# A change to a kernel

A Trainium2 kernel in raw Bass. Each change is traced through the code before it is run; then its result is given, and at the end why.

## The inputs

From the reference program:

~~~python
D_MODEL = 1024
BATCH = 1
SEQ = 256
DEPTH = 2
MLSTM_INNER = 2 * D_MODEL
MLSTM_HEADS = 4
MLSTM_HEAD_DIM = MLSTM_INNER // MLSTM_HEADS
MLSTM_CONV = 4
QKV_BLOCK = 4
MLSTM_CHUNK = 128
S5_GROUP = 16
S5_GROUPS = D_MODEL // S5_GROUP
S5_STATE = 64
S5_CHUNK = 128
DT_MIN = 0.001
DT_MAX = 0.1
D_FF = 2816
N_EXPERTS = 8
TOP_K = 2
N_EVEN = (DEPTH + 1) // 2
N_ODD = DEPTH // 2
DEEPNORM_ALPHA = (2 * DEPTH) ** 0.25
DEEPNORM_BETA = (8 * DEPTH) ** -0.25
LN_EPS = 1e-5
GRID_W = 64
CTX_LEN = 256
N_MIXERS = 3
EPS = 1e-6
ROPE_BASE = 10000.0
Q_BLOCK = 128
N_MOD = 6
MLA_HEADS = 8
MLA_NOPE = 128
MLA_ROPE = 64
MLA_V = 128
MLA_Q_RANK = 384
MLA_KV_RANK = 256
HG_HEADS = 8
HG_DK = D_MODEL // HG_HEADS
HG_DV = D_MODEL // HG_HEADS
HG_CHUNK = 64
DF_HEADS = 8
DF_DQK = D_MODEL // (2 * DF_HEADS)
DF_DV = 2 * DF_DQK
D_FF_2 = -(-(8 * D_MODEL) // (3 * 256)) * 256
N_MLA = (DEPTH + N_MIXERS - 1) // N_MIXERS
N_HG = (DEPTH + N_MIXERS - 2) // N_MIXERS
N_DF = DEPTH // N_MIXERS
def setup_inputs(seed=0):
    out = dict(first_inputs(seed))
    for name, value in second_inputs(seed + 1).items():
        if name != "x":
            out[name + "_2"] = value
    return out
def setup_inputs(seed=0):
    import zlib
    import numpy as np
    out = dict(_drawn_inputs(seed))
    spreads = {}
    factors = {'ada_b': 3.279,
     'ln_mix_g': 2.729,
     'ln_mix_b': 2.83,
     'ln_ffn_g': 2.924,
     'ln_ffn_b': 2.824,
     'mlstm_conv_b': 6.962,
     'mlstm_norm_w': 8.0,
     'mlstm_skip': 8.0,
     's5_lambda_re': 64.0,
     's5_lambda_im': 40.512,
     's5_b_re': 64.0,
     's5_b_im': 64.0,
     's5_c_re': 46.016,
     's5_c_im': 64.0,
     's5_log_dt': 55.424,
     's5_b_glu': 6.132,
     'norm1_w_2': 7.053,
     'norm2_w_2': 6.452,
     'mla_q_norm_w_2': 8.0,
     'mla_kv_norm_w_2': 8.0,
     'mla_qn_w_2': 8.0,
     'mla_qr_w_2': 8.0,
     'mla_kn_w_2': 8.0,
     'mla_kr_w_2': 8.0,
     'hg_o_norm_w_2': 27.082}
    for name, (base, spread) in spreads.items():
        noise = np.random.default_rng([zlib.crc32(name.encode()), seed]).standard_normal(out[name].shape)
        drawn = base * np.exp(spread * noise) if base else spread * noise
        out[name] = jnp.asarray(drawn.astype(out[name].dtype))
    for name, factor in factors.items():
        out[name] = (out[name] * factor).astype(out[name].dtype)
    return out
~~~

## The kernel

This version passes the check below. Parts that the changes do not touch are left out, as marked.

~~~python
from contextlib import ExitStack
import numpy as np
import concourse.bass as bass
from concourse import mybir
P = 128
F32 = mybir.dt.float32
ALU = mybir.AluOpType
ACT = mybir.ActivationFunctionType
AX = mybir.AxisListType
D = 1024
T = 256
DC = D // P
# ... lines 13 to 18 left out
DH = DI // NH
HC = DH // P
CONV = 4
FF = 2816
FC = FF // P
FSTEPS = FC // 2
NE = 8
SLOTS = 96
# ... lines 27 to 30 left out
AH = 8
# ... lines 32 to 34 left out
RING = 6
SLOT = 2048
NB = 4
# ... lines 38 to 40 left out
def shape_constants():
    p = np.arange(P)
    parts = {}
    def put(name, a):
        full = np.zeros((P, a.shape[1]), np.float32)
# ... lines 46 to 56 left out
    put("before", np.tile((np.arange(NE)[None] < np.arange(NE)[:, None]).reshape(1, -1), (P, 1)))
# ... lines 58 to 79 left out
    where, at = {}, 0
# ... lines 81 to 97 left out
def expert_tiles():
    order, late = [], None
# ... lines 100 to 143 left out
TILES = [("ada_a", 12), ("m_in", 16), ("ada_b", 36), ("m_out", 8), ("ffn0", 3 * FSTEPS), ("ada_c", 48), ("glu", 8),
         ("moe", 3 * FSTEPS * NE), ("mla_in", 3), ("mla_uq", 3), ("mla_ukv", 2), ("mla_o", 4),
         ("ffn2", 34), ("hg_z", 8), ("hg_q", 4), ("hg_i", 4), ("hg_g", 4), ("hg_o", 4),
         ("ffn3", 3 * FSTEPS)]
JOBS = [("params", 5), ("xT", 4), ("m_fold", 4), ("m_in", 16), ("m_qk", 16), ("m_fsel", 1),
        ("m_v", 8), ("m_cT", 1), ("m_rows", NH), ("m_head", 4 * NH),
# ... lines 150 to 156 stand in the diff
    _, cols = shape_constants()
    tile_of, job_of = reserve(TILES), reserve(JOBS)
    with ExitStack() as ctx:
        signals = {}
        def S(name):
            if name not in signals:
                signals[name] = ctx.enter_context(nc.semaphore(name))
            return signals[name]
        def sb(name, shape, scope=ctx):
            return scope.enter_context(nc.sbuf_tensor(name, shape, F32))
        loaded = [S(f"slot_loaded{i}") for i in range(RING)]
        tile_begun = S("tile_begun")
        bank_full = [S(f"bank_full{i}") for i in range(NB)]
        bank_out = [S(f"bank_out{i}") for i in range(NB)]
        psum = ctx.enter_context(nc.psum_tensor("psum", [P, 8, BANK], F32))
        ring = sb("ring", [P, RING, SLOT])
# ... lines 173 to 176 left out
        mod = sb("mod", [P, 4, 48, 2])
# ... lines 178 to 193 left out
        def val(base, it, inc):
            return base if it is None else it * inc + base
        more_loads = {tile_of["moe"] + n: 3 if two_experts(q) else 1
                      for n, (kind, q, _) in enumerate(EXPERT_TILES) if kind == "gate_up"}
        def wait_tile(pe, t, it=None, per=0):
            more = sum(n for m, n in more_loads.items() if m <= t and m % RING == t % RING)
            pe.wait_ge(loaded[t % RING], val(16 * (t // RING + 1 + more), it, 16 * (per // RING)))
        def wait_free(pe, j, it=None, per=0):
            if it is not None or j // NB > 0:
                pe.wait_ge(bank_out[j % NB], val(j // NB, it, per // NB))
        def wait_full(eng, j, it=None, per=0):
            eng.wait_ge(bank_full[j % NB], val(j // NB + 1, it, per // NB))
        def full(ins, j):
            ins.then_inc(bank_full[j % NB], 1)
        def out_of(ins, j):
            ins.then_inc(bank_out[j % NB], 1)
        def wait_out(eng, j, it=None, per=0):
            eng.wait_ge(bank_out[j % NB], val(j // NB + 1, it, per // NB))
        def bank(j):
            return psum[:, j % NB, :]
        def repeat(eng, n, g, body):
            whole = n // g
            if whole >= 2:
                with eng.Fori(0, whole) as it:
                    for j in range(g):
                        body(it, j)
                rest = whole * g
            else:
                rest = 0
            for j in range(rest, n):
                body(None, j)
        def after_two(eng, n, g, body):
            whole = (n - 2) // g
# ... lines 227 to 271 left out
        act_in = sb("act_in", [P, DC, T])
# ... lines 273 to 275 left out
        work = ExitStack()
# ... lines 277 to 283 left out
        order_ = sb("order", [P, 2, P], first)
# ... lines 285 to 306 left out
        work = ExitStack()
# ... lines 308 to 331 left out
        work = ExitStack()
# ... lines 333 to 357 left out
        T2 = 2 * T
        a2 = sb("a2", [P, DC, T2], second)
        ctxT = sb("ctxT", [P, DC, T], second)
        norm_gain = sb("norm_gain", [P, DC, 2], second)
        halves = (xT, ctxT)
        work = ExitStack()
# ... lines 364 to 377 left out
        oT = a2
# ... lines 379 to 381 left out
        mla_job = {key: job_of["mla_seq"] + n for n, key in enumerate(MLA_SEQ)}
# ... lines 383 to 385 left out
        def item_of(m):
            kind, h, n = MLA_ITEMS[m]
            rows = ROPE if kind in ("qr", "kr") else P
            weight = {"cq": "mla_q_norm_w_2", "ckv": "mla_kv_norm_w_2", "kr": "mla_kr_w_2", "qn": "mla_qn_w_2",
                      "qr": "mla_qr_w_2", "kn": "mla_kn_w_2"}[kind]
            slots = {"cq": (0, 1, 2), "ckv": (0, 1), "kr": (2,)}.get(kind, (m % 3,))
# ... lines 392 to 400 stand in the diff
        itok = sb("itok", [P, 4, D], work)
# ... lines 402 to 408 stand in the diff
        qh, gsil = act_in, act_in
        inverse_o = small[:, 8:24]
        state = kf
        N_LEV = len(LEVELS) + 2
        def span(tensor, offset, dims):
            return bass.AP(tensor, offset, [[tensor.shape[1] * tensor.shape[2] * tensor.shape[3], P]] + dims)
        def queries(h, a, b):
            at = h * T + a * P
            return span(ework2, at, [[2 * b, P // (2 * b)], [AH * T + b, 2], [1, b]])
        def att_blocks(g, cross):
            s, t = (1, 0) if cross else (0, 0)
            at = s * AH * T2 + 2 * g * T2 + T + t
            return span(lf, at, [[T2, 2], [(-1 if cross else 1) * AH * T2 + P, 2], [1, P]])
# ... lines 422 to 432 left out
        def _(sp):
            def load(t, width, shape, src, it=None, per=0):
                if it is not None or t >= RING:
                    sp.wait_ge(tile_begun, val(t - RING + 2, it, per))
                dst = ring[:, t % RING, 0:width]
                for pattern, dims in shape:
                    dst = dst.rearrange(pattern, **dims)
                sp.dma_start(dst, src).then_inc(loaded[t % RING], 16)
# ... lines 441 to 446 left out
            def ada(t0, mat, n0, tiles):
                def body(it, j):
                    s = step_of(it, j // 2, 3)
                    load_cols(t0 + j, mat, s * BANK + n0, BANK, k0=4 * (j % 2), kc=4, it=it, per=6)
# ... lines 451 to 455 left out
            def ffn(t0, gate, up, down, steps=FSTEPS):
# ... lines 457 to 462 left out
                def body(it, j):
                    s = step_of(it, j, 2)
                    t = t0 + 2 + 3 * j
                    pair(t, s + 1, it)
                    load_rows(t + 2, down, s * 256, it=it, per=6)
                repeat(sp, steps - 1, 2, body)
                load_rows(t0 + 3 * steps - 1, down, (steps - 1) * 256)
            def stage_prep():
                sp.dma_start(cst[:], const[:, 0:cst.shape[1]]).then_inc(S("params_in"), 16)
                sp.wait_ge(S("prow_zero"), 1)
                for dst, src in prow_dmas:
                    sp.dma_start(dst, src).then_inc(S("params_in"), 16)
# ... lines 475 to 482 left out
            def stage_mlstm():
                t0 = tile_of["m_in"]
# ... lines 485 to 488 left out
                t0 = tile_of["m_out"]
# ... lines 490 to 494 left out
            def stage_s5():
# ... lines 496 to 499 left out
                t0, glu = tile_of["glu"], w["s5_w_glu"][0]
# ... lines 501 to 503 left out
            def stage_moe():
                w13, down = w["moe_w13"][0], w["moe_w2"][0]
                def gate_up_part(t, dst, q, i, g0, n):
                    e, c = chunk_at(q, g0)
                    src = w13[e, 2 * i * P:2 * (i + 1) * P].rearrange("(k p) (u n) -> p k u n", p=P, u=2)
                    for u in range(2):
                        sp.dma_start(dst[:, :, u, g0 * P:(g0 + n) * P], src[:, :, u, c * P:(c + n) * P]
                                     ).then_inc(loaded[t % RING], 16)
                for n, (kind, q, i) in enumerate(EXPERT_TILES):
# ... lines 513 to 517 left out
                    sp.wait_ge(tile_begun, t - RING + 2)
                    dst = ring[:, t % RING].rearrange("p (k u n) -> p k u n", k=2, u=2)
# ... lines 520 to 539 left out
            def stage_ffn2():
                t0 = tile_of["ffn2"]
                def body(it, j):
                    s = step_of(it, j, 3)
                    load_cols(t0 + 2 * j, w["ffn_w1_2"][0], s * 256, 256, it=it, per=6)
                    load_cols(t0 + 2 * j + 1, w["ffn_w3_2"][0], s * 256, 256, it=it, per=6)
# ... lines 546 to 552 left out
                    load_cols(tile_of["hg_z"] + i, mat, D + 256 * i, 256)
                for i in range(4):
                    load_cols(tile_of["hg_q"] + i, mat, 256 * i, 256)
                for i in range(4):
                    load_cols(tile_of["hg_i"] + i, mat, 3 * D + 256 * i, 256)
# ... lines 558 to 582 left out
        def _(pe):
# ... lines 584 to 683 left out
                def down(t, i, last_step=False):
                    wait_tile(pe, t)
                    wait_out(pe, step_job(name, i) + 1)
                    for n in range(DC):
                        for k in range(2):
                            last = pe.matmul(psum[:, NB + n // 2, (n % 2) * T:(n % 2 + 1) * T],
                                             ring[:, t % RING, k * D + n * P:k * D + (n + 1) * P],
                                             hid[:, i % 2, k], start=i == 0 and k == 0 and n % 2 == 0,
                                             stop=last_step and k == 1,
                                             skip_group_check=True)
                            if n == 0 and k == 0:
                                last.then_inc(tile_begun, 1)
                        if last_step and n % 2:
                            last.then_inc(S(f"{name}_sum"), 1)
                    if not last_step:
                        last.then_inc(S(f"{name}_down"), 1)
# ... lines 700 to 902 left out
            def stage_moe():
# ... lines 904 to 949 left out
                    def gate_up(t, q, i):
                        wait_tile(pe, t)
                        tile = ring[:, t % RING].rearrange("p (k u n) -> p k u n", k=2, u=2)
                        for r in range(3):
                            for k in range(2):
                                for g in range(4):
                                    at = chunk_at(q, g)[0] * SLOTS + 32 * r
                                    last = pe.matmul(psum[32 * g:32 * g + 32, r, 0:2 * P].rearrange("p (u n) -> p u n", u=2),
                                                     xe[:, 2 * i + k, at:at + 32], tile[:, k, :, g * P:(g + 1) * P],
                                                     start=i == 0 and k == 0, stop=i == 3 and k == 1, skip_group_check=True)
                                    if (r, k, g) == (0, 0, 0):
                                        last.then_inc(tile_begun, 1)
                            if i == 3:
                                last.then_inc(S("moe_round_full"), 1)
# ... lines 964 to 968 left out
                    def down(t, q, i):
                        wait_tile(pe, t)
                        pe.wait_ge(S("moe_hidden_turned"), q + 1)
                        for g in (2 * i, 2 * i + 1):
                            e, c = chunk_at(q, g)
                            if c == 0:
                                pe.wait_ge(*((S("moe_y_out"), e) if e else (S("scatterT_out"), 4)))
                            for r in range(3):
                                for b in range(4):
                                    a = (g % 2) * D + b * T
                                    last = pe.matmul(psum[32 * b:32 * b + 32, DOWN + r // 2, (r % 2) * T:(r % 2 + 1) * T],
                                                     q_hidT[:, q % 2, r, 32 * g:32 * g + 32], ring[:, t % RING, a:a + T],
                                                     start=c == 0 and r != 1, stop=c == FC - 1, skip_group_check=True)
                                    if (g % 2, r, b) == (0, 0, 0):
                                        last.then_inc(tile_begun, 1)
                            if c == FC - 1:
                                last.then_inc(S("moe_y_full"), 1)
# ... lines 986 to 1017 left out
                def all_tokens():
# ... lines 1019 to 1033 left out
                    for n, (kind, q, i) in enumerate(EXPERT_TILES):
                        t = tile_of["moe"] + n
                        wait_tile(pe, t)
                        if kind == "gate_up":
# ... lines 1038 to 1040 left out
                            for k in range(2):
                                for u in range(2):
                                    for g in range(4):
# ... lines 1044 to 1046 left out
                                        if (k, u, g) == (0, 0, 0):
                                            last.then_inc(tile_begun, 1)
                            if i == 3:
                                last.then_inc(S("all_full"), 1)
                        else:
                            pe.wait_ge(S("all_hidden"), q + 1)
                            for k in range(2):
                                for m in range(DC):
                                    last = pe.matmul(psum[:, NB + m // 2, (m % 2) * T:(m % 2 + 1) * T],
                                                     ring[:, t % RING, k * D + m * P:k * D + (m + 1) * P],
                                                     all_hid[:, q % 2, 2 * i + k], start=False, stop=False,
                                                     skip_group_check=True)
                                    if k == 0 and m == 0:
                                        last.then_inc(tile_begun, 1)
# ... lines 1061 to 1072 left out
            def mm_wide(j, t, col0, rows, src, kc, width, first, before=None):
                wait_free(pe, j)
                for k in range(kc):
                    if before is not None:
                        before(k)
                    at = k * width + col0
                    last = pe.matmul(bank(j)[0:rows], ring[:, t % RING, at:at + rows], src(k), start=k == 0, stop=k == kc - 1)
                    if first and k == 0:
                        last.then_inc(tile_begun, 1)
                full(last, j)
            def rms2(i, src, n=4, between=None):
# ... lines 1084 to 1091 left out
            def both_ready(i):
                def wait(k):
                    pe.wait_ge(S("a2_lat_ready"), 8 * i + k + 1)
                    pe.wait_ge(S("a2_ctx_ready"), 8 * i + k + 1)
                return wait
            def stage_mla():
                rms2(0, rms_sq)
                for key in MLA_SEQ:
# ... lines 1100 to 1110 left out
                    name, h, n, rows, dst, weight, slots = item_of(m)
# ... lines 1112 to 1144 left out
                for kind, h, k in ATTN_SEQ:
# ... lines 1146 to 1162 left out
                    else:
# ... lines 1164 to 1169 left out
                        for s in range(2):
                            last = pe.matmul(psum[:, HEAD_OUT, T:T2], vtok[:, 2 + s, h * P:(h + 1) * P], probTs[h % 2][:, 4 + s],
# ... lines 1172 to 1174 left out
                for i in range(8):
                    t = tile_of["mla_o"] + i // 2
                    if i % 2 == 0:
                        wait_tile(pe, t)
# ... lines 1179 to 1217 stand in the diff
                    t = tile_of["hg_z"] + i // 2
                    if i % 2 == 0:
                        wait_tile(pe, t)
                    mm_wide(job_of["hg_z"] + i, t, P * (i % 2), P, lambda k: a2[:, k], DC, 256, i % 2 == 0,
                            both_ready(2) if i == 0 else None)
                for i in range(4):
                    mm_pair(tile_of["hg_q"] + i, job_of["hg_q"] + i, lambda k: a2[:, k, 0:T])
                def values(i):
                    t, j = tile_of["hg_i"] + i // 2, job_of["hg_i"] + i
# ... lines 1227 to 1229 left out
                    for a in range(2):
                        tok = (2 * (i % 2) + a) * P
                        for k in range(DC):
                            last = pe.matmul(bank(j)[:, a * T:(a + 1) * T], a2[:, k, tok:tok + P],
                                             ring[:, t % RING, k * 256:(k + 1) * 256], start=k == 0, stop=k == DC - 1)
                            if i % 2 == 0 and a == 0 and k == 0:
                                last.then_inc(tile_begun, 1)
# ... lines 1237 to 1239 left out
                def level(lev):
                    pe.wait_ge(S("ek_ready"), lev + 1)
                    if lev == 0:
                        wait_out(pe, job_of["hg_q"] + 3)
# ... lines 1244 to 1271 left out
                wait_out(pe, job_of["hg_i"] + 7)
# ... lines 1273 to 1286 left out
                for h in range(AH):
# ... lines 1288 to 1291 left out
                    for d in range(2):
                        last = pe.matmul(o, state[:, d, h, T:T + P], (qf, qb)[d][:, h], start=False, stop=d == 1,
                                         skip_group_check=True)
# ... lines 1295 to 1316 left out
            def stage_ffn3():
                rms2(3, rms_sq3, 2)
                ffn("ffn3", FSTEPS, lambda k: pe.wait_ge(S("a2_lat_ready"), 24 + k + 1))
# ... lines 1320 to 1336 left out
        def _(act):
# ... lines 1338 to 1353 left out
            def silu_steps(name, steps, between=None, before_last=None):
                sil = ffn_bufs[name][1]
                def body(it, i):
                    j = step_job(name, i)
                    wait_full(act, j, it, 4)
                    if it is not None or i >= 2:
                        wait_out(act, step_job(name, i - 2) + 1, it, 4)
                    out_of(act.activation(sil[:, i % 2].rearrange("p a t -> p (a t)"), bank(j), ACT.Silu), j)
# ... lines 1362 to 1495 left out
            def stage_moe():
# ... lines 1497 to 1502 left out
                def few_tokens():
                    for g in range(16):
                        act.wait_ge(S("gathered"), g + 1)
                        act.activation(xe[:, g // 2, (g % 2) * 4 * SLOTS:(g % 2 + 1) * 4 * SLOTS],
                                       psum[:, g % 4, 0:4 * SLOTS], ACT.Copy).then_inc(S("gathered_out"), 1)
# ... lines 1508 to 1532 left out
                    for q in range(QUADS):
                        for r in range(3):
                            act.wait_ge(S("moe_round_full"), 3 * q + r + 1)
                            act.activation(q_sil[:, r], psum[:, r, 0:P], ACT.Silu).then_inc(S("moe_silu"), 1)
# ... lines 1537 to 1542 left out
                def all_tokens():
                    for q in range(QUADS):
                        act.wait_ge(S("all_full"), q + 1)
                        act.activation(all_sil, psum[:, 0:4, 0:T], ACT.Silu).then_inc(S("all_silu"), 1)
# ... lines 1547 to 1558 left out
            def rms2(i, dst, ready, halves_in, n=4):
# ... lines 1560 to 1567 left out
            def rms2_ctx(i, m, shift):
                for c in range(DC):
                    act.wait_ge(S("a2_ctx_scaled"), 4 * i + c // 2 + 1)
                    act.activation(a2[:, c, T:T2], a2[:, c, T:T2], ACT.Identity, bias=mod[:, m, shift + c, 1:2],
                                   scale=norm_gain[:, c, 1:2]).then_inc(S("a2_ctx_ready"), 1)
            def stage_mla():
                rms2(0, rms_sq, lambda c: act.wait_ge(S("x2_ready"), c // 2 + 1), (0,))
# ... lines 1575 to 1582 left out
                for kind, m, c in MLA_SEQ:
# ... lines 1584 to 1587 left out
                    elif kind == "P":
                        name, h, n, rows, dst, weight, slots = item_of(m)
# ... lines 1590 to 1593 left out
                        at = c if n > 1 else h
# ... lines 1595 to 1600 left out
                for kind, h, k in ATTN_SEQ:
                    if kind == "S":
                        act.wait_ge(S("max_ready"), 3 * h + k + 1)
                        for a in range(1 if k < 2 else 2):
                            n = T2 if k < 2 else T
                            at = 2 * k + a
                            last = act.activation(prob[:, h % 2, k, a * n:(a + 1) * n], score_bank(h, k)[:, a * n:(a + 1) * n],
                                                  ACT.Exp, bias=smax[:, h % 2, at:at + 1], scale=ATT_SCALE,
                                                  accum_out=smax[:, h % 2, 8 + at:9 + at])
                        last.then_inc(S("prob_exp"), 1)
                    elif kind == "T":
                        act.wait_ge(S("probT_full"), 3 * h + k + 1)
                        src = psum[:, P_TURNED]
                        if k < 2:
                            dst, src = probTs[h % 2][:, 0:4, k * P:(k + 1) * P], src.rearrange("p (s t) -> p s t", t=P)
                        else:
                            dst = probTs[h % 2][:, 4:6].rearrange("p s (a t) -> p a s t", a=2)
                            src = src.rearrange("p (a s t) -> p a s t", a=2, s=2)
                        act.activation(dst, src, ACT.Copy).then_inc(S("probT_out"), 1)
                    else:
                        act.wait_ge(S("head_full"), h + 1)
                        act.activation(oT[:, h], psum[:, HEAD_OUT], ACT.Copy).then_inc(S("head_out"), 1)
# ... lines 1623 to 1644 stand in the diff
                act.wait_ge(S("lb_logits_ready"), 1)
                act.activation(lbs[:, 0], lbs[:, 0], ACT.Sigmoid).then_inc(S("lb_ready"), 1)
                for i in range(16):
                    j = job_of["hg_z"] + i
# ... lines 1649 to 1652 left out
                for i in range(4):
                    j = job_of["hg_q"] + i
                    wait_full(act, j)
                    out_of(act.activation(qh[:, 2 * i:2 * i + 2], bank(j).rearrange("p (a t) -> p a t", a=2), ACT.Copy), j)
# ... lines 1657 to 1666 left out
                def keys(lev):
# ... lines 1668 to 1673 left out
                    act.activation(hi_half(ek, b), hi_half(kf[:, 1, :, 0:T], b), ACT.Copy).then_inc(S("ek_ready"), 1)
# ... lines 1675 to 1691 left out
            def stage_ffn3():
                rms2(3, rms_sq3, lambda c: wait_out(act, job_of["hg_o"] + c // 2), (0,), 2)
# ... lines 1694 to 1711 left out
        def _(dve):
# ... lines 1713 to 1767 left out
            def hidden_steps(name, steps, between=None):
                hid, sil = ffn_bufs[name]
                def body(it, i):
                    j = step_job(name, i) + 1
                    wait_out(dve, j - 1, it, 4)
                    wait_full(dve, j, it, 4)
                    if it is not None or i >= 2:
                        dve.wait_ge(S(f"{name}_down"), val(i - 1, it, 2))
                    up = bank(j).rearrange("p (a t) -> p a t", a=2)
                    out_of(dve.tensor_tensor(hid[:, i % 2], sil[:, i % 2], up, ALU.mult), j)
# ... lines 1778 to 2151 left out
            def rms2(i, m, norm, shift, dst):
# ... lines 2153 to 2170 left out
            def stage_mla():
                rms2(0, 2, "norm1_w_20", 0, [a2[:, :, 0:T], a2[:, :, T:T2]])
                for kind, m, c in MLA_SEQ:
                    if kind != "S":
                        continue
                    name, h, n, rows, dst, weight, slots = item_of(m)
# ... lines 2177 to 2217 left out
            def residual2(j0, m, gate):
                for c in range(DC):
                    j = j0 + c
                    wait_full(dve, j)
                    for k in range(2):
                        last = dve.scalar_tensor_tensor(halves[k][:, c], bank(j)[:, k * T:(k + 1) * T],
# ... lines 2224 to 2246 stand in the diff
                                  ).then_inc(S("lb_logits_ready"), 1)
                dve.wait_ge(S("lb_ready"), 1)
                dve.tensor_scalar(lbs[:, 1], lbs[:, 0], -1.0, 1.0, ALU.mult, ALU.add)
                dve.drain()
                for d in range(2):
                    for h in range(AH):
                        i = d * AH + h
                        wait_out(dve, job_of["hg_z"] + i)
# ... lines 2255 to 2267 left out
                wait_out(dve, job_of["hg_q"] + 3)
                dve.tensor_tensor(qf, qh[:], f, ALU.mult).then_inc(S("qf_ready"), 1)
                def att_out(lev):
                    for g in range(4):
                        dve.wait_ge(S("att_full"), 4 * lev + g + 1)
                        src = psum[:, NB + g].rearrange("p (h a t) -> p h a t", h=2, a=2)
                        dst = att_blocks(g, lev == N_LEV - 1)
# ... lines 2275 to 2322 left out
            def stage_ffn3():
                rms2(3, 3, "norm2_w_21", 24, [act_in[:]])
                hidden_steps("ffn3", FSTEPS)
                for c in range(DC):
                    if c % 2 == 0:
                        dve.wait_ge(S("ffn3_sum"), c // 2 + 1)
                    dve.scalar_tensor_tensor(xT[:, c], psum[:, NB + c // 2, (c % 2) * T:(c % 2 + 1) * T],
                                             mod[:, 3, 40 + c, 0:1], xT[:, c], ALU.mult, ALU.add).then_inc(S("x_final"), 1)
# ... lines 2331 to 2341 left out
        def _(pool):
# ... lines 2343 to 2414 left out
            with pool.Fori(1, DC) as c:
                for i in range(4):
                    turn_back(c, i)
            for kind, m, c in MLA_SEQ:
                if kind == "S":
                    name, h, n, rows, dst, weight, slots = item_of(m)
                    st = nstat[0:rows, m % 2]
                    pool.wait_ge(S("nrstd_ready"), m + 1)
                    for k in range(n):
                        d = dst[0:rows, k if n > 1 else h]
                        pool.tensor_tensor(d, d, st, ALU.mult)
                    pool.drain()
                    for k in range(n):
# ... lines 2428 to 2433 stand in the diff
            pool.tensor_tensor(qb, qh[:], f, ALU.mult).then_inc(S("qb_ready"), 1)
            for lev in range(1, N_LEV):
                b = LEVELS[lev - 1] if lev < N_LEV - 1 else P
                shape = [P, AH, T // (2 * b), b]
                f_lo, f_hi = lo_half(f, b)[:, :, :, 0:1], hi_half(f, b)[:, :, :, 0:1]
                if lev < N_LEV - 1:
                    pool.wait_ge(S("ek_ready"), lev + 1)
                    pool.drain()
                    pool.tensor_tensor(hi_half(k, b), hi_half(k, b), f_lo.broadcast_to(shape), ALU.mult
# ... lines 2443 to 2445 left out
                pool.tensor_tensor(lo_half(qb, b), lo_half(qb, b), f_hi.broadcast_to(shape), ALU.mult
# ... lines 2447 to 2468 left out
~~~

## The check

Each version is built for the chip and then run in the instruction-level simulator with its race detector on. The run must end, and the outputs must be finite and agree with the reference within bounds. A version can fail by a data race, a semaphore race, a deadlock, NaN or inf, wrong values, a read of memory that it has not written, or a refusal by the build. The simulator fills memory that was never written with NaN and refuses most reads of bytes that still belong to an earlier tile.

## Change 1, to the kernel above

~~~diff
--- before.py
+++ after.py
@@ -150,7 +150,7 @@
         ("m_out", 4), ("ln0", 4), ("ffn0", 2 * FSTEPS - 2), ("s_bT", 4), ("ffn0_last", 2), ("s_cT", 4), ("ln1", 4),
         ("s_pair", NPAIR), ("glu", 8), ("ln2", 4), ("router", 1), ("u_tok", 4), ("places", 1), ("ctxT", 4), ("ln3", 4), ("rms0", 3),
         ("mla_seq", len(MLA_SEQ)), ("rope", AH + 1), ("mla_o", 8), ("rms1", 3),
-        ("ffn2", 4 * FSTEPS), ("rms2", 3), ("hg_z", 16), ("hg_q", 4), ("hg_i", 8), ("hg_g0", 1),
+        ("rms2", 3), ("hg_z", 16), ("hg_q", 4), ("hg_i", 8), ("hg_g0", 1),
         ("hg_g1", 1), ("hg_wk", 8), ("hg_g2", 1), ("hg_state", 4), ("hg_g3", 1), ("hg_sums", 1), ("hg_spread", 4), ("hg_o", 4), ("rms3", 3),
         ("ffn3", 2 * FSTEPS - 2), ("ffn3_last", 2), ("outT", 4)]
 def build_program(nc, w, const, out):
@@ -392,9 +392,42 @@
             return kind, h, n, rows, mla_buf[kind], weight, slots
         work = ExitStack()
         hid2 = sb("hid2", [P, FC, T2], work)
-        sil2 = sb("sil2", [P, 2, T2], work)
+        x_rows = sb("x_rows", [P, 16, T], work)
+        w_sums = sb("w_sums", [P, 2, 4, 4 * P], work)
+        hid_diff = sb("hid_diff", [P, FC // 2, T], work)
+        quads = sb("quads", [P, 2, 4 * T], work)
+        with_sixth = sb("with_sixth", [P, T], work)
+        with_two = sb("with_two", [P, 2, T], work)
         work.close()
         rms_sq2 = hid2[:, 0:DC]
+        x_sums, first_prod = x_rows[:, 0:12].rearrange("p (i k) t -> p i k t", k=4), x_rows[:, 14:16]
+        rms_sq_hg = x_rows.rearrange("p r t -> p (r t)").rearrange("p (c t) -> p c t", t=T2)
+        N_GATE_UP = 2 * FSTEPS
+        a2_flat = a2.rearrange("p c t -> p (c t)")
+        hid_t2 = a2_flat[:, 0:FC // 2 * T].rearrange("p (k t) -> p k t", t=T)
+        hid_t4_tail = a2_flat[:, FC // 2 * T:FC // 2 * T + 3 * T].rearrange("p (k t) -> p k t", t=T)
+        def hid_t4(k):
+            return act_in[:, k] if k < 8 else hid_t4_tail[:, k - 8]
+        PRODUCT_AT = {1: (0, 0), 2: (0, 1), 5: (1, 0), 7: (1, 1), 3: (2, 0), 4: (2, 1), 6: (3, 0)}
+        def product_bank(side, m):
+            b, half = PRODUCT_AT[m]
+            return psum[:, 4 * side + b, half * T:(half + 1) * T]
+        def two_products(side, b):
+            return psum[:, 4 * side + b].rearrange("p (m t) -> p m t", t=T)
+        def weight_quarters(n):
+            tile = ring[:, (tile_of["ffn2"] + n) % RING]
+            if n < N_GATE_UP:
+                v = tile.rearrange("p (e k f s) -> p e k f s", e=2, k=4, f=2)
+                return {(f, e): v[:, e, :, f] for f in range(2) for e in range(2)}
+            kp = 2 if (n - N_GATE_UP) % 6 < 5 else 1
+            v = tile[:, 0:kp * 1024].rearrange("p (k e q f s) -> p k e q f s", k=kp, e=2, q=2, f=2)
+            return {(f, e): v[:, :, e, :, f] for f in range(2) for e in range(2)}
+        def weight_sums(n):
+            w4 = w_sums[:, n % 2]
+            if n < N_GATE_UP:
+                return [w4[:, i].rearrange("p (k s) -> p k s", s=P) for i in range(4)]
+            kp = 2 if (n - N_GATE_UP) % 6 < 5 else 1
+            return [w4[:, i, 0:kp * 256].rearrange("p (k q s) -> p k q s", k=kp, q=2) for i in range(4)]
         work = ExitStack()
         lf = sb("lf", [P, 2, AH, T2], work)
         kf = sb("kf", [P, 2, AH, T2], work)
@@ -402,7 +435,6 @@
         ework2 = sb("ework2", [P, 2, AH, T], work)
         lbs = sb("lbs", [P, 3, 16], work)
         work.close()
-        rms_sq_hg = itok.rearrange("p a d -> p (a d)").rearrange("p (c t) -> p c t", t=T2)
         ework = a2.rearrange("p c t -> p (c t)").rearrange("p (k h t) -> p k h t", k=2, h=AH)
         qb, qf = ework2[:, 0], ework2[:, 1]
         ek = ctxT
@@ -1179,39 +1211,73 @@
                     mm_wide(job_of["mla_o"] + i, t, P * (i % 2), P, lambda k: oT[:, k], DC, 256, i % 2 == 0)
             def stage_ffn2():
                 rms2(1, rms_sq2)
-                t0, j0 = tile_of["ffn2"], job_of["ffn2"]
+                t0 = tile_of["ffn2"]
                 for k in range(DC):
                     both_ready(1)(k)
-                def body(it, i):
-                    for half in range(2):
-                        t = t0 + 2 * i + half
-                        wait_tile(pe, t, it, 6)
-                        for n in range(2):
-                            j = j0 + 4 * i + 2 * half + n
-                            wait_free(pe, j, it, 12)
-                            for k in range(DC):
-                                last = pe.matmul(bank(j), ring[:, t % RING, k * 256 + n * P:k * 256 + (n + 1) * P],
-                                                 a2[:, k], start=k == 0, stop=k == DC - 1)
-                                if n == 0 and k == 0:
-                                    last.then_inc(tile_begun, 1)
-                            full(last, j)
-                repeat(pe, FSTEPS, 3, body)
-                for i in range(12):
-                    t, k0 = t0 + 22 + i, 4 * (i % 6)
-                    wait_tile(pe, t)
-                    if i == 0:
-                        wait_out(pe, j0 + 4 * FSTEPS - 1)
-                    if i == 6:
-                        pe.wait_ge(S("x_mid_ready"), 4)
-                    kc = min(4, FC - k0)
-                    order = [(n, k) for n in range(4) for k in range(kc)] if i % 6 == 5 else [(n, k) for k in range(kc) for n in range(4)]
-                    for n, k in order:
-                        last = pe.matmul(psum[:, NB + n], ring[:, t % RING, k * 512 + n * P:k * 512 + (n + 1) * P],
-                                         hid2[:, k0 + k], start=k0 + k == 0, stop=k0 + k == FC - 1)
-                        if n == 0 and k == 0:
-                            last.then_inc(tile_begun, 1)
-                        if k0 + k == FC - 1:
-                            last.then_inc(S("ffn2_sum"), 1)
+                def gate_up(n):
+                    wait_tile(pe, t0 + n)
+                    if n >= 2:
+                        pe.wait_ge(S("quads_out"), n - 1)
+                    quarter, sums, side = weight_quarters(n), weight_sums(n), n % 2
+                    operands = {1: (quarter[0, 0], lambda k: a2[:, k, 0:T]),
+                                2: (quarter[0, 1], lambda k: a2[:, 4 + k, 0:T]),
+                                3: (sums[3], lambda k: a2[:, 4 + k, T:T2]),
+                                5: (sums[0], lambda k: x_sums[:, 0, k]),
+                                6: (sums[1], lambda k: x_sums[:, 1, k]),
+                                7: (sums[2], lambda k: a2[:, k, T:T2]),
+                                4: (quarter[1, 1], lambda k: x_sums[:, 2, k])}
+                    for m, (held, moving) in operands.items():
+                        if m == 3:
+                            pe.wait_ge(S("w_sums_ready"), n + 1)
+                        if n == 0 and m in (5, 6, 7, 4):
+                            pe.wait_ge(S("x_sums_ready"), {5: 1, 6: 2, 7: 3, 4: 4}[m])
+                        for k in range(4):
+                            last = pe.matmul(product_bank(side, m), held[:, k], moving(k), start=k == 0, stop=k == 3)
+                            if m == 1 and k == 0:
+                                last.then_inc(tile_begun, 1)
+                        if m == 2:
+                            last.then_inc(S("first_full"), 1)
+                    last.then_inc(S("quads_full"), 1)
+                def down(n):
+                    half, kk = divmod(n - N_GATE_UP, 6)
+                    wait_tile(pe, t0 + n)
+                    pe.wait_ge(S("w_sums_ready"), n + 1)
+                    if half == 0:
+                        pe.wait_ge(S("hid_diff_ready"), min(2 * kk + 2, FC // 2))
+                    quarter, sums, kp = weight_quarters(n), weight_sums(n), 2 if kk < 5 else 1
+                    operands = {1: (quarter[0, 0], lambda g: hid2[:, 2 * g, 0:T]),
+                                2: (quarter[0, 1], lambda g: hid2[:, 2 * g + 1, 0:T]),
+                                3: (sums[3], lambda g: hid2[:, 2 * g + 1, T:T2]),
+                                5: (sums[0], lambda g: hid2[:, 2 * g, T:T2]),
+                                6: (sums[1], lambda g: hid_t2[:, g]),
+                                7: (sums[2], lambda g: hid_diff[:, g]),
+                                4: (quarter[1, 1], hid_t4)}
+                    if n == N_GATE_UP:
+                        pe.wait_ge(S("quads_out"), N_GATE_UP)
+                        order = [(q, m) for m in (1, 2, 3, 5, 7, 6, 4) for q in range(2)]
+                    else:
+                        order = [(q, m) for q in range(2) for m in (1, 2, 6, 5, 7, 3, 4)]
+                    for at, (q, m) in enumerate(order):
+                        if half == 1 and kk == 0 and m == 1:
+                            pe.wait_ge(S("down_out"), q + 1)
+                        if half == 0 and m in (6, 4) and q == 0 and kk in (0, 3):
+                            pe.wait_ge(S("hid_t_ready"), (2 if kk else 0) + (1 if m == 6 else 2))
+                        held, moving = operands[m]
+                        for k in range(kp):
+                            last = pe.matmul(product_bank(q, m), held[:, k, q], moving(2 * kk + k),
+                                             start=kk == 0 and k == 0 and m in (1, 5, 3, 6), stop=kk == 5,
+                                             skip_group_check=True)
+                            if at == 0 and k == 0:
+                                last.then_inc(tile_begun, 1)
+                        if kk == 5 and m in (2, 6, 7, 4):
+                            last.then_inc(S("down_full"), 1)
+                        if kk == 5 and q == 1 and m == 3 or kk < 5 and at == 13:
+                            last.then_inc(S("quads_full"), 1)
+                for n in range(N_GATE_UP):
+                    gate_up(n)
+                for n in range(N_GATE_UP, N_GATE_UP + 12):
+                    down(n)
+                pe.wait_ge(S("down_out"), 3)
             def stage_hg():
                 rms2(2, rms_sq_hg)
                 for i in range(16):
@@ -1623,22 +1689,23 @@
             def stage_ffn2():
                 rms2(1, rms_sq2, lambda c: wait_out(act, job_of["mla_o"] + c), (0, 1))
                 rms2_ctx(1, 2, 24)
-                j0 = job_of["ffn2"]
-                def body(it, i):
-                    for n in range(2):
-                        j = j0 + 4 * i + n
-                        wait_full(act, j, it, 12)
-                        if it is not None or i >= 1:
-                            wait_out(act, j - 2, it, 12)
-                        out_of(act.activation(sil2[:, n], bank(j), ACT.Silu), j)
-                for i in range(3):
-                    body(None, i)
-                whole = (FSTEPS - 3) // 3
-                with act.Fori(0, whole) as it:
-                    for i in range(3):
-                        body(it, 3 + i)
-                for i in range(3 + 3 * whole, FSTEPS):
-                    body(None, i)
+                def first_out(n):
+                    if n >= 2:
+                        act.wait_ge(S("quads_out"), n - 1)
+                    act.wait_ge(S("first_full"), n + 1)
+                    act.activation(first_prod[:, n % 2], product_bank(n % 2, 1), ACT.Copy).then_inc(S("first_out"), 1)
+                for i in range(FSTEPS):
+                    first_out(2 * i)
+                    first_out(2 * i + 1)
+                    act.wait_ge(S("quads_out"), 2 * i + 1)
+                    act.activation(quads[:, i % 2], quads[:, i % 2], ACT.Silu).then_inc(S("gate_silu_ready"), 1)
+                act.wait_ge(S("quads_out"), N_GATE_UP)
+                for half in range(2):
+                    for q in range(2):
+                        if half:
+                            act.wait_ge(S("down_out"), q + 1)
+                        act.wait_ge(S("down_full"), 8 * half + 4 * q + 1)
+                        act.activation(first_prod[:, q], product_bank(q, 1), ACT.Copy).then_inc(S("first_out"), 1)
             def stage_hg():
                 rms2(2, rms_sq_hg, lambda c: act.wait_ge(S("x_mid_ready"), c + 1), (0, 1))
                 rms2_ctx(2, 3, 0)
@@ -2224,23 +2291,81 @@
                                                         mod[:, m, gate + c, k:k + 1], halves[k][:, c], ALU.mult, ALU.add)
                     out_of(last, j)
             def stage_ffn2():
+                t0 = tile_of["ffn2"]
+                def form_weight_sums(n):
+                    wait_tile(dve, t0 + n)
+                    if n >= 2:
+                        dve.wait_ge(S("quads_full"), n - 1)
+                    quarter, (s1, s2, s3, s4) = weight_quarters(n), weight_sums(n)
+                    dve.tensor_tensor(s1, quarter[1, 0], quarter[1, 1], ALU.add)
+                    dve.tensor_tensor(s3, quarter[0, 0], quarter[1, 0], ALU.subtract)
+                    dve.drain()
+                    dve.tensor_tensor(s2, s1, quarter[0, 0], ALU.subtract)
+                    dve.drain()
+                    dve.tensor_tensor(s4, quarter[0, 1], s2, ALU.subtract).then_inc(S("w_sums_ready"), 1)
+                form_weight_sums(0)
                 rms2(1, 2, "norm2_w_20", 24, [a2[:, :, 0:T], a2[:, :, T:T2]])
-                j0 = job_of["ffn2"]
-                def body(it, i):
-                    for n in range(2):
-                        j = j0 + 4 * i + 2 + n
-                        wait_out(dve, j - 2, it, 12)
-                        wait_full(dve, j, it, 12)
-                        at = val(2 * i + n, it, 6)
-                        out_of(dve.tensor_tensor(hid2[:, bass.ds(at, 1), :], sil2[:, n:n + 1], bank(j)[:, None, :],
-                                                 ALU.mult), j)
-                repeat(dve, FSTEPS, 3, body)
-                for c in range(DC):
-                    dve.wait_ge(S("ffn2_sum"), c + 1)
-                    for k in range(2):
-                        last = dve.scalar_tensor_tensor(halves[k][:, c], psum[:, NB + c % 4, k * T:(k + 1) * T],
-                                                        mod[:, 2, 40 + c, k:k + 1], halves[k][:, c], ALU.mult, ALU.add)
-                    last.then_inc(S("x_mid_ready"), 1)
+                dve.wait_ge(S("a2_ctx_ready"), 16)
+                dve.drain()
+                x11, x12, x21, x22 = a2[:, 0:4, 0:T], a2[:, 0:4, T:T2], a2[:, 4:8, 0:T], a2[:, 4:8, T:T2]
+                dve.tensor_tensor(x_sums[:, 0], x12, x11, ALU.subtract).then_inc(S("x_sums_ready"), 1)
+                dve.drain()
+                dve.tensor_tensor(x_sums[:, 1], x22, x_sums[:, 0], ALU.subtract).then_inc(S("x_sums_ready"), 1)
+                dve.tensor_tensor(x12, x22, x12, ALU.subtract).then_inc(S("x_sums_ready"), 1)
+                dve.drain()
+                dve.tensor_tensor(x_sums[:, 2], x21, x_sums[:, 1], ALU.subtract).then_inc(S("x_sums_ready"), 1)
+                form_weight_sums(1)
+                def gate_up_quads(n):
+                    i, side = n // 2, n % 2
+                    dst = hid2[:, 2 * i:2 * i + 2].rearrange("p c t -> p (c t)") if n % 2 else quads[:, i % 2]
+                    dve.wait_ge(S("quads_full"), n + 1)
+                    dve.wait_ge(S("first_out"), n + 1)
+                    dve.tensor_tensor(dst[:, 0:T], first_prod[:, side], product_bank(side, 2), ALU.add)
+                    dve.tensor_tensor(with_sixth[:], first_prod[:, side], product_bank(side, 6), ALU.add)
+                    dve.drain()
+                    dve.tensor_tensor(with_two[:], with_sixth[:, None, :].broadcast_to([P, 2, T]), two_products(side, 1), ALU.add)
+                    dve.drain()
+                    dve.tensor_tensor(dst[:, T:3 * T].rearrange("p (m t) -> p m t", t=T), with_two[:],
+                                      two_products(side, 2), ALU.add)
+                    dve.tensor_tensor(dst[:, 3 * T:4 * T], with_two[:, 1], product_bank(side, 5), ALU.add
+                                      ).then_inc(S("quads_out"), 1)
+                    dve.drain()
+                    if n % 2:
+                        dve.wait_ge(S("gate_silu_ready"), i + 1)
+                        dve.tensor_tensor(dst, dst, quads[:, i % 2], ALU.mult).then_inc(S("hid_pair_ready"), 1)
+                def down_quads(half, q):
+                    full, c, dst = 8 * half + 4 * q, 4 * half + 2 * q, quads[:, q]
+                    def to_residual(f, k):
+                        at = (2 * f + k) * T
+                        return dve.scalar_tensor_tensor(halves[k][:, c + f], dst[:, at:at + T], mod[:, 2, 40 + c + f, k:k + 1],
+                                                        halves[k][:, c + f], ALU.mult, ALU.add)
+                    dve.wait_ge(S("first_out"), N_GATE_UP + 2 * half + q + 1)
+                    dve.tensor_tensor(dst[:, 0:T], first_prod[:, q], product_bank(q, 2), ALU.add)
+                    dve.wait_ge(S("down_full"), full + 2)
+                    dve.tensor_tensor(with_sixth[:], first_prod[:, q], product_bank(q, 6), ALU.add)
+                    dve.drain()
+                    to_residual(0, 0)
+                    dve.wait_ge(S("down_full"), full + 3)
+                    dve.tensor_tensor(with_two[:], with_sixth[:, None, :].broadcast_to([P, 2, T]), two_products(q, 1), ALU.add)
+                    dve.drain()
+                    dve.tensor_tensor(dst[:, 3 * T:4 * T], with_two[:, 1], product_bank(q, 5), ALU.add)
+                    dve.drain()
+                    to_residual(1, 1)
+                    dve.wait_ge(S("down_full"), full + 4)
+                    dve.tensor_tensor(dst[:, T:3 * T].rearrange("p (m t) -> p m t", t=T), with_two[:],
+                                      two_products(q, 2), ALU.add).then_inc(S("down_out"), 1)
+                    dve.drain()
+                    to_residual(0, 1).then_inc(S("x_mid_ready"), 1)
+                    to_residual(1, 0).then_inc(S("x_mid_ready"), 1)
+                for n in range(N_GATE_UP):
+                    gate_up_quads(n)
+                    form_weight_sums(n + 2)
+                for n in range(N_GATE_UP, N_GATE_UP + 12):
+                    if n % 6 == 3:
+                        for q in range(2):
+                            down_quads((n - N_GATE_UP) // 6, q)
+                    if n + 2 < N_GATE_UP + 12:
+                        form_weight_sums(n + 2)
             def stage_hg():
                 rms2(2, 3, "norm1_w_21", 0, [a2[:, :, 0:T], a2[:, :, T:T2]])
                 dve.tensor_tensor(lbs[:, 0], col("lb", 16, 16), col("lb", 0, 16), ALU.subtract
@@ -2428,6 +2553,24 @@
                         d = dst[0:rows, k if n > 1 else h]
                         last = pool.tensor_scalar(d, d, col(weight, k)[0:rows], None, ALU.mult)
                     last.then_inc(S("item_normed"), 1)
+            for i in range(FSTEPS):
+                pool.wait_ge(S("hid_pair_ready"), i + 1)
+                pool.tensor_tensor(hid_diff[:, i], hid2[:, 2 * i + 1, T:T2], hid2[:, 2 * i, T:T2], ALU.subtract)
+                pool.drain()
+                pool.tensor_tensor(hid2[:, 2 * i, T:T2], hid2[:, 2 * i, T:T2], hid2[:, 2 * i, 0:T], ALU.subtract
+                                   ).then_inc(S("hid_diff_ready"), 1)
+            pool.wait_ge(S("quads_full"), N_GATE_UP)
+            pool.drain()
+            by_pair = hid2.rearrange("p (k e) t -> p k e t", e=2)
+            for a, b in ((0, 6), (6, FC // 2)):
+                pool.tensor_tensor(hid_t2[:, a:b], by_pair[:, a:b, 1, T:T2], by_pair[:, a:b, 0, T:T2], ALU.subtract
+                                   ).then_inc(S("hid_t_ready"), 1)
+                pool.drain()
+                c = min(b, 8)
+                last = pool.tensor_tensor(act_in[:, a:c], by_pair[:, a:c, 1, 0:T], hid_t2[:, a:c], ALU.subtract)
+                if b > c:
+                    last = pool.tensor_tensor(hid_t4_tail[:, 0:b - c], by_pair[:, c:b, 1, 0:T], hid_t2[:, c:b], ALU.subtract)
+                last.then_inc(S("hid_t_ready"), 1)
             f, k = lf[:, 1, :, 0:T], kf[:, 1, :, 0:T]
             pool.wait_ge(S("forget_ready"), 2)
             wait_out(pool, job_of["hg_q"] + 3)
~~~

### Trace

1. The hunks in order.
 - JOBS drops `("ffn2", 4 * FSTEPS)`.
 - Buffers: `sil2` goes. `x_rows`, `w_sums`, `hid_diff`, `quads`, `with_sixth` and `with_two` come. Views are added over `a2`, `act_in` and `psum` (all eight banks), and `rms_sq_hg` moves from `itok` to `x_rows`.
 - PE: `gate_up` and `down` form seven products. Semaphores: `quads_full`, `first_full`, `down_full`.
 - ACT copies product 1 (`first_out`) and applies Silu (`gate_silu_ready`).
 - DVE forms weight sums, input sums and output quarters (`w_sums_ready`, `x_sums_ready`, `quads_out`, `hid_pair_ready`, `down_out`, `x_mid_ready`).
 - Pool forms `hid_diff`, `hid_t2` and `hid_t4` (`hid_diff_ready`, `hid_t_ready`).

2. Jobs. FSTEPS = 22 // 2 = 11, so 44 jobs disappear. 44 % 4 = 0, so every later job keeps its bank, and every count falls by 11 on the waiting and incrementing side alike. No shift.

3. Algebra, writing A for weight quarters (f, e) and B for inputs. s1 = A21+A22, s3 = A11-A21, s2 = s1-A11, s4 = A12-s2. `x_sums` hold T1 = B12-B11, T2 = B22-T1 and B21-T2, and `x12` becomes T3 = B22-B12. The fourth sum is negated from the usual one, so product 4 must be added rather than subtracted. `two_products(side, 1)` holds P5 and P7, so `with_two` is (P1+P6+P5, P1+P6+P7). Adding bank 2 (P3, P4) gives C12 and C21, and `with_two[:, 1]` + P5 gives C22. Signs are right.

4. Layout. A gate tile is 8 chunks by 256 columns, read as (e k f s) with k=4: chunk 4e+k, column half f. A down tile is 4 chunks by 512 columns, read as (k e q f s): chunk 2k+e, column chunk 2q+f. The short sixth tile has 2 chunks, kp = 1. On the input side, gate uses `a2` chunks k and 4+k; down uses `hid2` 2g and 2g+1. They match. Residual chunk c+f = 4*half+2q+f also matches.

5. Does the extra DVE read of ring tiles escape the reload guard? The reload of tile t's slot waits for tile t+1 to begin on PE. PE passes `wait_ge(S("w_sums_ready"), n + 1)` in tile n before that, and DVE posts it after its last read of the tile. The wait on `loaded` likewise precedes any later increment. `tile_begun` gets exactly one increment per tile, at m=1 in gate_up and at==0 in down. Closed.

6. First trips. DVE runs form(0), rms2, x sums, form(1), quads(0). PE gate_up(0) needs `w_sums_ready` 1 and `x_sums_ready` 1..4; gate_up(1) needs `w_sums_ready` 2. quads(0) needs `quads_full` 1 and `first_out` 1. form(2) needs `quads_full` 1, freeing sums slot 0. gate_up(2) needs `quads_out` 1, freeing side 0. Middle, i=5: ACT does first_out(10), first_out(11), then Silu at `quads_out` 11; DVE quads(11) waits for `first_out` 12 and `gate_silu_ready` 6. No cycle.

7. Input sums in place: can `x12 = x22 - x12` race? DVE waits `a2_ctx_ready` 16, covering ACT's context half. The latent half's writer is among left-out lines; the DVE rms2 takes that destination, and a drain follows. PE never reads x12; product 7 waits for `x_sums_ready` 3. The printed lines hold.

8. PSUM, gate phase. Side 0 is banks 0-3, side 1 is banks 4-7. P1 then P2 share bank 0, each completed before the next start. The Trainium skill's PSUM page states that a start clears bits and not data, so P1 survives P2's start. ACT reads bank 0 only after `first_full`, posted by P2's last matmul, and DVE reads it only after `first_out`. PE's earlier ring users of banks 0-3 are read out before `a2` becomes ready. Every DVE op has at most one PSUM input, which the same page requires.

9. Down phase, half 0. n=22 waits `quads_out` 22. Starts fall on m in (1, 5, 3, 6) at kk=0, k=0; 2, 7 and 4 follow 1, 5 and 3 in both orders, so they find cleared bits and overwrite. Later passes accumulate. Increments at kk=5 come in order 2, 6, 7, 4, making `down_full` 1..4 for q=0 and 5..8 for q=1. DVE's +2 covers P6; +3 covers P5 and P7 since 5 precedes 7; +4 covers 3 and 4. ACT's +1 covers bank 0. Each reader's bank has no further PE write until `down_out` q+1 lets half 1 start.

10. `quads_full` at kk=5 fires at q=1, m=3, before m=4. Product 4 reads `quarter[1, 1]`, not the sums, so the slot is free. One increment per tile holds, giving n+1.

11. Last trips on DVE: n % 6 == 3 at n=27 and n=33, half 0 and half 1. form(28) is at n=26, waiting `quads_full` 27; PE down(28) needs `w_sums_ready` 29 and `down_out` 1. form(29) comes after both down_quads(0, ·), which need only down(27) and ACT. n=31 makes form(33). No wait looks ahead.

12. Pool. `hid_diff` uses the old B12 before the drain, then `hid2[2i, T:T2]` becomes T1. down kk waits `min(2 * kk + 2, 11)`, covering its pairs. `hid_t2` overwrites `a2` only after `quads_full` 22, when PE has finished reading `a2`; DVE's reads came earlier. PE waits 1 and 2 at kk=0 for g 0..5, then 3 and 4 at kk=3 for g 6..10; g 8..10 come from the tail, floats 2816..3584 of 4096. Operands are all in SBUF, legal for this engine.

13. Overlays. New scope: 45056+16384+16384+11264+8192+1024+2048 = 100352 bytes; the hg scope is 98496, so the peak grows by at most 1856. The rest of the total is left out. `rms_sq_hg` chunk 7 covers `first_prod`; ACT writes it after `x_mid_ready` 8, posted after DVE's last read. `x_rows` lies within `kf`, whose writers follow the hg_z matmuls, after PE reads the squares. `lbs` overlies `with_two`, both DVE at that point, with drains between. The first write of `w_sums` needs the attention buffers dead; PE's mla_o matmuls follow them, and DVE's residual consumption of those jobs lies in left-out ordering.

14. Leaving the stage: could rms2's bank 0-3 writes meet DVE? PE ends with `pe.wait_ge(S("down_out"), 3)`, which is half 1, q=0, the last use of side 0. Banks 4-7 are next used after the new `a2`, which needs every `x_mid_ready`.

15. No fault was found on any schedule. The riskiest new access is Pool's overwrite of `a2` with `hid_t2`, closed by `pool.wait_ge(S("quads_full"), N_GATE_UP)`. Remaining doubt lies in the SBUF total and unseen handovers. The forecast is a pass.

Verdict before the run: it passes the check (chance of passing: 82 in 100).

### Result

The version passed the check.

## Why change 1 passed

A near version failed with a data race:

~~~text
RaceCondition: Single-core race (core 0)
WRITE(itok) without proper synchronization with prior op READ(w_sums) which is PE instruction #10197, but this WRITE is only synchronized with PE instructions through #10195.
Prior Instruction I-17815 :  PE Matmult out=[dt.float32@psum_set+2560:[[4096, 128], [1, 256]]] in=[dt.float32@hid2_set+10496:[[11264, 128], [1, 256]], dt.float32@w_sums_set+2176:[[4096, 128], [1, 128]]] start_tensor_calc=False stop_tensor_calc=True tile_size=(128, 128) tile_position=(0, 0) 
[cut]
~~~

From that version to this one:

~~~diff
--- before.py
+++ after.py
@@ -393,13 +393,14 @@
         work = ExitStack()
         hid2 = sb("hid2", [P, FC, T2], work)
-        x_sums = sb("x_sums", [P, 3, 4, T], work)
+        x_rows = sb("x_rows", [P, 16, T], work)
         w_sums = sb("w_sums", [P, 2, 4, 4 * P], work)
         hid_diff = sb("hid_diff", [P, FC // 2, T], work)
         quads = sb("quads", [P, 2, 4 * T], work)
-        first_prod = sb("first_prod", [P, 2, T], work)
         with_sixth = sb("with_sixth", [P, T], work)
         with_two = sb("with_two", [P, 2, T], work)
         work.close()
         rms_sq2 = hid2[:, 0:DC]
+        x_sums, first_prod = x_rows[:, 0:12].rearrange("p (i k) t -> p i k t", k=4), x_rows[:, 14:16]
+        rms_sq_hg = x_rows.rearrange("p r t -> p (r t)").rearrange("p (c t) -> p c t", t=T2)
         N_GATE_UP = 2 * FSTEPS
         a2_flat = a2.rearrange("p c t -> p (c t)")
@@ -435,5 +436,4 @@
         lbs = sb("lbs", [P, 3, 16], work)
         work.close()
-        rms_sq_hg = itok.rearrange("p a d -> p (a d)").rearrange("p (c t) -> p c t", t=T2)
         ework = a2.rearrange("p c t -> p (c t)").rearrange("p (k h t) -> p k h t", k=2, h=AH)
         qb, qf = ework2[:, 0], ework2[:, 1]
~~~

The easiest place to break is the squares buffer of the next norm. ACT may write chunk c once `act.wait_ge(S("x_mid_ready"), c + 1)` holds, and counts 1 to 4 come from half 0 of the down product. ACT's queue has then passed only `down_full` 13, posted by q=1's product 2. PE may still be running products 6, 5, 7, 3 and 4.

The near version put `rms_sq_hg` over `itok`. With buffers laid in order, `itok` starts at byte 65536 of this area, exactly at slot 1 of `w_sums` (57344 + 8192). Tile 33 uses slot 1. The message's operand `w_sums_set+2176` is 2048 + 128, the q=1 part of s1; `psum_set+2560` is product 5's half of bank 5. PE is ordered through #10195, likely product 2, and #10197 is product 5. The writer is likely ACT's square of chunk 0.

The line `rms_sq_hg = x_rows.rearrange(...)` removes this. Chunks 0 to 5 cover `x_sums`, which PE read only in gate tiles; chunk 6 covers unused rows; chunk 7 covers `first_prod` and waits for count 8, after DVE's last read. The deciding rule, from the code and the message, is that a wait orders only what precedes its increment.

On a chip. No chip run of this version is shown, and a pass in the simulator leaves that open.

The trace in hindsight. The forecast was right. Step 13 came closest to deciding it: it checked the moved `rms_sq_hg`, but of the earlier buffers under it only `first_prod`, against chunk 7. Chunks 0 to 5 over `x_sums`, and the counts 1 to 6 that release them, went untested. Step 15 called the `hid_t2` overwrite of `a2` the riskiest access, whereas the near run failed at the squares buffer. Step 13's totals, 100352 and 98496 bytes, hold. Steps 7, 8, 13 and 14 leaned partly on left-out lines for `a2`'s latent writer, earlier bank readers, the attention handover and the norm's banks. The pass settles these and the space total for the simulator.

To carry over. When a scratch view moves over buffers of an earlier stage, list for each chunk the wait that releases its write, and check that every engine's last read and last write of those bytes, the writer's own included, is complete by that wait's increment or one already passed on the writer's queue, or, for the writer's own, by an explicit drain of its engine before the write.
